# A change to a kernel

A Trainium2 kernel in raw Bass for eight cores. Each change is traced through the code before it is run; then its result is given, and at the end why.

## The inputs

From the reference program:

~~~python
D_MODEL = 1024
BATCH = 1
SEQ = 128
DEPTH = 1
DEC_BATCH = 1
DEC_SEQ = 2048
PAST_LEN = 256
GRID_W = 64
CHUNK = 128
D_A = 1024
H_A = 4
DH_A = D_A // H_A
D_B = 1024
G_B = 4
DG_B = D_B // G_B
N_IF = 2 * 2 * H_A
N_IN = 5 * D_A + N_IF + 3 * D_B + 2 * D_MODEL
EPS = 1e-6
kernel_name = "hybrid_mlstm_gmlp_diffusion_step"
_drawn_inputs = setup_inputs
def setup_inputs(seed: int = 0) -> dict:
    key = jax.random.key(seed)
    ks = jax.random.split(key, 20)
    nrm = lambda k, shape, s: jax.random.normal(k, shape, jnp.float32) * s
    f_bias = jnp.linspace(3.0, 6.0, H_A, dtype=jnp.float32)
    b_if = jnp.stack([nrm(ks[9], (DEPTH, 2, H_A), 0.1),
                      f_bias + nrm(ks[10], (DEPTH, 2, H_A), 0.1)], axis=2)
    return {
        "x_prompt": nrm(ks[0], (BATCH, SEQ, D_MODEL), 1.0),
        "x_sample": nrm(ks[1], (DEC_BATCH, DEC_SEQ, D_MODEL), 1.0),
        "c": nrm(ks[2], (DEC_BATCH, D_MODEL), 1.0),
        "state_C": nrm(ks[3], (DEC_BATCH, DEPTH, 2, H_A, DH_A, DH_A), 0.5),
        "state_n": nrm(ks[4], (DEC_BATCH, DEPTH, 2, H_A, DH_A), 0.5),
        "state_m": nrm(ks[5], (DEC_BATCH, DEPTH, 2, H_A), 1.0),
        "c_ctx": nrm(ks[6], (D_MODEL,), 1.0),
        "norm_g": 1.0 + nrm(ks[7], (DEPTH, D_MODEL), 0.02),
        "w_ada": nrm(ks[8], (DEPTH, D_MODEL, 3 * D_MODEL), 0.5 * D_MODEL ** -0.5),
        "b_ada": nrm(ks[11], (DEPTH, 3 * D_MODEL), 0.02),
        "w_in": nrm(ks[12], (DEPTH, D_MODEL, N_IN), D_MODEL ** -0.5),
        "b_if": b_if,
        "g_sgu": 1.0 + nrm(ks[13], (DEPTH, D_B), 0.02),
        "w_s": nrm(ks[14], (DEPTH, G_B, CHUNK, CHUNK), CHUNK ** -0.5),
        "b_s": 1.0 + nrm(ks[15], (DEPTH, G_B, CHUNK), 0.1),
        "w_proj_a": nrm(ks[16], (DEPTH, D_A, D_MODEL), D_A ** -0.5),
        "w_proj_b": nrm(ks[17], (DEPTH, D_B, D_MODEL), D_B ** -0.5),
        "w_out": nrm(ks[18], (DEPTH, D_MODEL, D_MODEL), D_MODEL ** -0.5),
        "norm_f": 1.0 + nrm(ks[19], (D_MODEL,), 0.02),
    }
def setup_inputs(seed=0):
    import zlib
    import numpy as np
    out = dict(_drawn_inputs(seed))
    spreads = {}
    factors = {'state_C': 8.0,
     'state_n': 4.378,
     'state_m': 6.591,
     'g_sgu': 8.0,
     'b_s': 4.942,
     'norm_f': 2.84}
    for name, (base, spread) in spreads.items():
        noise = np.random.default_rng([zlib.crc32(name.encode()), seed]).standard_normal(out[name].shape)
        drawn = base * np.exp(spread * noise) if base else spread * noise
        out[name] = __import__('jax').numpy.asarray(drawn.astype(out[name].dtype))
    for name, factor in factors.items():
        out[name] = (out[name] * factor).astype(out[name].dtype)
    return out
~~~

## The kernel

This version passes the check below. Parts that the changes do not touch are left out, as marked.

~~~python
from contextlib import ExitStack
import numpy as np
import concourse.bass as bass
from concourse import mybir
F32 = mybir.dt.float32
F32R = mybir.dt.float32r
ALU = mybir.AluOpType
ACT = mybir.ActivationFunctionType
AX = mybir.AxisListType
CORES = 8
P = 128
D = 1024
KT = D // P
H = 4
DH = D // H
# ... lines 16 to 18 left out
N_IF = 4 * H
LAT = 16
OWNC = LAT // CORES
OWN = OWNC * P
CTXO = P // CORES
TOK = CTXO + OWN
REM = LAT - OWNC
NCH = 1 + OWNC + REM
HO = TOK + P
NU = 2 + REM // 2
PAIRS = KT // 2
PER_PAIR = 4
MOD_UNITS = PAIRS * PER_PAIR
EPS = 1e-6
# ... lines 33 to 41 left out
PASSES = ((1, 0), (0, 1), (0, 0))
class Step:
    def __init__(self, kind, j, g, units, i):
        self.kind, self.j, self.g, self.units, self.i, self.p = kind, j, g, units, i, i % 2
def make_steps():
# ... lines 47 to 53 left out
    for kind, j in order:
        n = 4 if kind == "kv" else 2
        units = list(range(unit, unit + n))
# ... lines 57 to 60 left out
STEPS, UNITS = make_steps()
# ... lines 62 to 73 left out
FIRST_PART = [s for s in STEPS if FIRST["q"] <= s.i < FIRST["kv"]]
SPILL = {n: (OUT_TO[s.kind], (n - (s.kind in ("z", "zb"))) % 3) for n, s in enumerate(FIRST_PART) if s.kind in OUT_TO}
BY_ACT = ("q", "o", "u", "ga", "gb")
def spills_before(slot, n):
    return sum(m < n and at == slot for m, (_, at) in SPILL.items())
def staged_before(n, by_act):
    return sum((s.kind in BY_ACT) == by_act for s in FIRST_PART[:n])
HOOKS = {i: [] for i in range(len(STEPS) + 1)}
MID = {LATE + 5: [("mix", k) for k in range(4)]}
for _at, _name, _arg in [
        (5, "mix", 4), (5, "mix", 5), (5, "mix", 6), (5, "mix", 7), (6, "scores", 0), (7, "heads", 0), (8, "turn", 0), (8, "scores", 1), (9, "heads", 1),
        (10, "turn", 1), (10, "scores", 2), (10, "cscores", 0), (11, "heads", 2), (12, "turn", 2), (12, "scores", 3), (12, "cden", 0),
        (13, "heads", 3), (14, "turn", 3), (14, "cheads", 0), (15, "ckeys", 0), (16, "cstate", 0)]:
    HOOKS[LATE + _at].append((_name, _arg))
# ... lines 88 to 95 stand in the diff
_at = 0
for _name, _n in (("ident", P), ("ones", P), ("sum_parts", 2), ("b_ada", 3 * KT), ("norm_g", KT), ("upto", 2 * P), ("role", 2 * REM * H),
                  ("rolemask", 2 * REM * H), ("cmask", 2 * CTXO), ("cupto", 2 * CTXO), ("pair_if", N_IF), ("b_if", N_IF), ("m0", 2 * H),
                  ("g_sgu", KT), ("norm_f", KT)):
    CONST[_name] = (_at, _at + _n)
    _at += _n
N_CONST = _at
N_FIRST = CONST["norm_g"][1]
def build(nc):
# ... lines 105 to 129 left out
    def sem(name):
        return top.enter_context(nc.semaphore(name))
    def sb(stack, name, shape, dt=F32):
        return stack.enter_context(nc.sbuf_tensor(name, shape, dt))
    with top:
# ... lines 135 to 152 left out
        modT = sb(top, "modT", [P, 3 * KT, 2])
        modA = sb(top, "modA", [P, KT, 2])
        rcol = sb(top, "rcol", [P, 4 + 3])
        neghalf = sb(top, "neghalf", [P, 1])
# ... lines 157 to 171 left out
        ident, ones, pair_if, sum_parts = (const(n) for n in ("ident", "ones", "pair_if", "sum_parts"))
# ... lines 173 to 176 left out
        b_ada, norm_g, g_sgu, norm_f = (const(n) for n in ("b_ada", "norm_g", "g_sgu", "norm_f"))
# ... lines 178 to 219 left out
        yT, uz, yblo = same_place(late, ("yT", [P, KT, TOK], F32), ("uz", [P, KT, TOK], F32), ("yblo", [P, KT, TOK], F32R))
        mg_sum, mglo = raw_and_part(late, "mglo", [P, KT, TOK])
        ga_ring = [sb(late, f"ga_ring{s}", [P, 2, TOK]) for s in range(2)]
        haT, yalo = raw_and_part(late, "yalo", [P, KT, TOK])
        ybhi, mghi, vb = same_place(late, ("ybhi", [P, KT, TOK], F32R), ("mghi", [P, KT, TOK], F32R), ("vb", [P, OWNC + 1, D], F32))
# ... lines 225 to 236 left out
        zs = [sb(late, f"zs{s}", [P, 2, TOK]) for s in range(2)]
        vss = sb(late, "vss", [P, 2, OWNC + 1])
# ... lines 239 to 250 left out
        yacc = sb(late, "yacc", [P, 2, TOK])
# ... lines 252 to 254 left out
        xown = qT
        late.close()
        blk = [top.enter_context(nc.psum_tensor(f"blk{p}", [P, 2, 512], F32)) for p in range(2)]
        side01 = top.enter_context(nc.psum_tensor("side01", [P, 2, 512], F32))
        side2 = top.enter_context(nc.psum_tensor("side2", [P, 512], F32))
        side3 = top.enter_context(nc.psum_tensor("side3", [P, 512], F32))
        side = [side01[:, 0, :], side01[:, 1, :], side2[:, :], side3[:, :]]
# ... lines 262 to 264 left out
        w_hi, w_split, w_used = sem("w_hi"), sem("w_split"), sem("w_used")
# ... lines 266 to 284 left out
        late_loaded = {n: sem(f"late_{n}") for n in ("small", "q", "o", "u", "gb", "xown")}
# ... lines 286 to 298 left out
        y_made, ysq_made, y_step, ysum, ycol, yms, ypow, ydiag, ybcast, y_scaled, y_stored = (
            sem(n) for n in ("y_made", "ysq_made", "y_step", "ysum", "ycol", "yms", "ypow", "ydiag", "ybcast", "y_scaled", "y_stored"))
        y_half, y_weighted = sem("y_half"), sem("y_weighted")
        def w_raw(n):
            return wraw_end[:, :] if SLOT[n] == RING - 1 else wraw[:, SLOT[n], :]
        def w_part(r, n):
            if SLOT[n] == RING - 1:
                return (whi_end, wlo_end)[r][:, :]
            return (whi, wlo)[r][:, SLOT[n], :]
# ... lines 308 to 323 left out
        def roots(u):
            at = 2 * (u % 2) if u else 4
# ... lines 326 to 331 left out
        STEP_OF = [0, 1] + [3 + (u - 2) * 9 // 4 for u in range(2, NU)]
# ... lines 333 to 339 left out
        for n, (first, last) in enumerate(MODULATED):
            at = STEP_OF[last] + 3
# ... lines 342 to 350 left out
        GROUPED = [(0, 3, 1)] + [(3 + at, min(4, REM - at), 1 + min(at + 4, REM)) for at in range(0, REM, 4)]
# ... lines 352 to 367 left out
        def block_done(eng, s):
            if s.kind == "kv" and s.g < GROUPS - 1:
                eng.wait_ge(kv_done, s.j * (GROUPS - 1) + s.g + 1)
            else:
                eng.wait_ge(w_used, s.units[-1] + 1)
# ... lines 373 to 381 left out
        with nc.Block() as block:
            @block.sync
            def _(sp):
# ... lines 385 to 433 left out
                for f in range(0, KT, 2):
                    sp.wait_ge(y_scaled, f // 2 + 1)
                    sp.dma_start(y_out[:, f:f + 2, :], yT[:, f:f + 2, :]).then_inc(y_stored, 16)
                sp.wait_ge(y_stored, 16 * KT // 2)
            @block.gpsimd
            def _(pool):
                nc.gpsimd.memset(neghalf[:, :], -0.5).then_inc(half_made, 1)
# ... lines 441 to 443 left out
                def tree(u):
                    nonlocal steps_of_tree
                    pool.wait_ge(sq_done, u)
                    if u == 1:
                        sq = h_raw(0, 1)
                        part = [sq[:, 0:n, :] for n in (4, 2, 1)], [sq[:, n:2 * n, :] for n in (4, 2, 1)]
                    else:
                        sq = h_raw(0, u).rearrange("p c k t -> p c (k t)")
                        part = [sq[:, :, 0:n * P] for n in (4, 2, 1)], [sq[:, :, n * P:2 * n * P] for n in (4, 2, 1)]
# ... lines 453 to 460 left out
                def power(u):
                    pool.wait_ge(ms_done, u + 1)
                    if u:
                        nc.gpsimd.tensor_tensor(roots(u), roots(u), neghalf[:, 0:1].broadcast_to([P, len(token_tiles(u))]), ALU.pow).then_inc(pow_done, 1)
# ... lines 465 to 488 left out
                pool.wait_ge(w_used, STEPS[LAST_KV].units[-1] + 1)
# ... lines 490 to 494 left out
                def after(step):
                    pool.wait_ge(w_used, STEPS[LATE + step].units[-1] + 1)
# ... lines 497 to 509 left out
                nc.gpsimd.tensor_tensor(vss[:, 1, :], vss[:, 1, :], neghalf[:, 0:1].broadcast_to([P, OWNC + 1]),
                                        ALU.pow).then_inc(vpow_done, 1)
# ... lines 512 to 524 left out
                pool.dma_start(xown[:, :, :], x_own).then_inc(late_loaded["xown"], 16)
                y_steps = 0
                def sum_squares(j):
                    nonlocal y_steps
                    pool.wait_ge(ysq_made, j + 1)
                    op = nc.gpsimd.tensor_tensor(yacc[:, min(j, 1), :], zs[j % 2][:, 0, :], zs[j % 2][:, 1, :], ALU.add)
                    if j:
# ... lines 532 to 534 left out
                        op = nc.gpsimd.tensor_tensor(yacc[:, 0, :], yacc[:, 0, :], yacc[:, 1, :], ALU.add)
                    op.then_inc(ysum, 1)
                    pool.wait_ge(ysum, j + 1)
                for h in range(H):
                    if h < 2:
                        pool.wait_ge(mg32, h + 1)
                        pool.dma_start(ga_ring[h][:, :, :], own_d[3][:, 2 * h + 4:2 * h + 6, :]).then_inc(ga_loaded[h], 16)
                    if h == 3:
                        sum_squares(0)
                        sum_squares(1)
                    if h == 0:
# ... lines 546 to 554 stand in the diff
                def split(n):
                    act.wait_ge(w_loaded[SLOT[n]], 16 * SLOT[:n + 1].count(SLOT[n]))
                    nc.scalar.activation(w_part(0, n), w_raw(n), ACT.Copy).then_inc(w_hi, 1)
                def square(u):
                    act.wait_ge(x_loaded[u if u < 2 else 2 + u % 2], 16 if u < 2 else 32 * (u // 2))
                    nc.scalar.activation(h_raw(0, u), raw_x(u), ACT.Square).then_inc(sq_done if u else first_sq, 1)
                def modulate(n, half):
# ... lines 562 to 566 left out
                    for k in HALVES[half]:
                        h32 = hrem_raw[1][:, 2 * (first - 2):2 * (last - 1), k, :] if n else hown_raw[1][:, k, TOK:HO]
                        done = nc.scalar.activation(h32, h32, ACT.Identity, bias=modT[:, shift_of(k), r:r + 1], scale=modA[:, k, r:r + 1])
                    done.then_inc(h32_done, 1)
                def high(n, c):
                    act.wait_ge(h32_done, 2 * (n + 1))
                    nc.scalar.activation(chunk_part(0, c), chunk_raw(1, c), ACT.Copy).then_inc(hhi_done, 1)
                def high_pair(j):
                    act.wait_ge(pair32, j + 1)
                    two = slice(2 * j, 2 * j + 2)
                    nc.scalar.activation(hown[0][:, two, 0:TOK], hown_raw[1][:, two, 0:TOK], ACT.Copy).then_inc(pair_hi, 1)
                def evacuate(s):
                    b = blk[s.p]
                    n = s.i - FIRST["q"]
                    if s.kind in BY_ACT + ("z", "zb"):
                        block_done(act, s)
                        if spills_before(n % 3, n):
                            act.wait_ge(spilled[n % 3], 16 * spills_before(n % 3, n))
                        if s.kind in ("q", "u"):
                            nc.scalar.activation(stage[n % 3], b[:, :, 0:TOK], ACT.Copy,
                                                 scale=DH ** -0.5 if s.kind == "q" else 1.0).then_inc(stage_act, 1)
                        else:
                            nc.scalar.activation(stage[n % 3], b[:, :, 0:TOK], ACT.Sigmoid).then_inc(stage_act if s.kind in BY_ACT else z_sig, 1)
                    elif s.kind == "kv":
                        block_done(act, s)
                        for c in range(2):
                            m = chunk_number(s, c)
                            if m == 0:
                                act.wait_ge(chain, 22)
                            if m >= SLOTS:
                                act.wait_ge(own_done, (m - SLOTS) // 2 + 1)
                            nc.scalar.activation(kslot[m % SLOTS][0], b[:, c, 0:DH], ACT.Copy,
                                                 scale=ew[:, 2 * s.g + c, s.j:s.j + 1])
                            nc.scalar.activation(vslot[m % SLOTS][0][:, 0:DH], b[:, c, DH:2 * DH], ACT.Copy).then_inc(kv_hi, 1)
                    elif s.kind == "kT":
                        block_done(act, s)
                        nc.scalar.activation(kT[:, 2 * s.j:2 * s.j + 2, :], b[:, :, 0:NK], ACT.Copy).then_inc(kT_made, 1)
                    elif s.kind == "vb":
                        block_done(act, s)
                        cols = slice(s.j * DH, (s.j + 1) * DH)
                        nc.scalar.activation(vb[:, 0:2, cols], b[:, 0, :].rearrange("p (c n) -> p c n", c=2), ACT.Copy)
                        nc.scalar.activation(vb[:, 2, cols], b[:, 1, 0:DH], ACT.Copy).then_inc(vb_made, 1)
                    elif s.kind == "pa":
                        act.wait_ge(mg32, s.j + 1)
                        nc.scalar.activation(mghi[:, 2 * s.j:2 * s.j + 2, :], mg_sum[:, 2 * s.j:2 * s.j + 2, :], ACT.Copy).then_inc(mg_hi, 1)
                    elif s.kind == "out":
                        if s.j >= 2:
                            act.wait_ge(ysum, s.j - 1)
                        if s.j < 3:
# ... lines 616 to 624 stand in the diff
                        for d in range(2):
                            act.wait_ge(g_made, 2 * h + d + 1)
                            nc.scalar.activation(sc[:, d, :], Gb[:, d, :], ACT.Exp, bias=MS[:, d * H + h:d * H + h + 1],
                                                 scale=-1.0).then_inc(sc_made, 1)
                        for d in range(2):
                            act.wait_ge(arg_made, 2 * h + d + 1)
                            cut = P if d else 2 * P
                            for c, (lo, hi) in enumerate(((0, cut), (cut, 3 * P))):
                                last = nc.scalar.activation(pr[:, d, lo:hi], pr[:, d, lo:hi], ACT.Exp, bias=X[:, d, 1 + c, h:h + 1])
# ... lines 634 to 637 left out
                    elif name == "mix" and arg == KT - 1:
                        act.wait_ge(yb32, KT)
                        nc.scalar.activation(ybhi[:, :, :], uz[:, :, :], ACT.Copy).then_inc(yb_hi, 1)
                def high_ya(n):
                    lo, hi = YA_TILES[n]
                    act.wait_ge(ya32, n + 1)
                    nc.scalar.activation(yahi[:, lo:hi, :], haT[:, lo:hi, :], ACT.Copy).then_inc(ya_hi, 1)
# ... lines 645 to 655 left out
                nc.scalar.activation(few_if[0], wif, ACT.Copy).then_inc(wif_hi, 1)
# ... lines 657 to 663 left out
                for s in STEPS:
# ... lines 665 to 667 left out
                    if i == CH:
                        act.wait_ge(chain, 2)
                        nc.scalar.activation(AB, AB, ACT.Exp, scale=-1.0).then_inc(chain, 1)
# ... lines 671 to 676 left out
                    for at, n in enumerate(ahead(s)):
                        split(n)
                        if at == 0:
                            for u in SQUARED_AT[i]:
                                square(u)
                            for part in MODULATED_AT[i]:
                                modulate(*part)
                    for part in HIGH_AT[i]:
                        high(*part)
                    if i == LATE + 3:
                        act.wait_ge(em_arg, 1)
                        nc.scalar.activation(em[:, :, :, :], em[:, :, :, :], ACT.Exp, scale=-1.0).then_inc(em_made, 1)
                    if i == LATE + 4:
                        act.wait_ge(cem_arg, 1)
                        nc.scalar.activation(cem[:, :, :], cem[:, :, :], ACT.Exp, scale=-1.0).then_inc(cem_made, 1)
                    if i == FIRST["kT"]:
                        act.wait_ge(vb_made, 4)
                        for c in range(OWNC + 1):
                            if c:
                                act.wait_ge(vss_done, c)
# ... lines 697 to 707 stand in the diff
                def take(b):
                    if uses[b]:
                        pe.wait_ge(side_read[b], uses[b])
                    elif b < 2:
                        pe.wait_ge(s_made, H * GROUPS)
# ... lines 713 to 717 left out
                    return side[b]
                def full(inst, b):
                    inst.then_inc(side_full[b], 1)
                def mod_products(m):
                    j, uu = m // PER_PAIR, m % PER_PAIR
                    pe.wait_ge(m_loaded[m], 16)
                    if uu == 0 and j >= 2:
                        pe.wait_ge(rows_taken, j - 1)
                    half, cols = uu % 2, slice((uu // 2) * DH, (uu // 2 + 1) * DH)
                    for k in range(4):
                        q = 32 * k
                        last = nc.tensor.matmul(blk[1][q:q + 32, j % 2, cols], csil[:, 4 * half + k, :], w_mod_at(m)[:, k * DH:(k + 1) * DH],
                                                start=(half == 0), stop=(half == 1), tile_position=(0, q))
                    last.then_inc(m_used, 1)
                def first_products(s, K):
                    uu, k = K // 4, K % 4
                    n = s.units[uu]
                    for f in range(2):
                        for q, (l, r) in enumerate(PASSES):
# ... lines 737 to 752 stand in the diff
                        pe.wait_ge(*block_read(STEPS[s.i - 2]))
                    if s.kind == "kv":
                        if s.j == 0:
                            pe.wait_ge(h_ready, 1 + 2 * s.g + 2)
                        for uu, n in enumerate(s.units):
                            if s.g == 0:
                                pe.wait_ge(w_split, n + 1)
                            for c in range(2):
                                for k in range(2):
                                    K = 2 * uu + k
                                    for q, (l, r) in enumerate(PASSES):
                                        last = nc.tensor.matmul(b[:, c, :], hrem[l][:, 2 * s.g + c, K, :],
                                                                w_part(r, n)[:, k * 512:(k + 1) * 512],
                                                                start=(K == 0 and q == 0), stop=(K == KT - 1 and q == 2))
                            if s.g == GROUPS - 1 and uu < 3:
                                last.then_inc(w_used, 1)
                        last.then_inc(w_used if s.g == GROUPS - 1 else kv_done, 1)
                    elif s.kind in ("v", "vb"):
                        for c in range(OWNC + 1):
                            lo = CTXO + c * P
                            out = b[:, c // 2, (c % 2) * DH:(c % 2 + 1) * DH]
                            for uu, n in enumerate(s.units):
                                pe.wait_ge(w_split, n + 1)
                                for k in range(4):
                                    K = 4 * uu + k
                                    for q, (l, r) in enumerate(PASSES):
                                        last = nc.tensor.matmul(out, hown[l][:, K, lo:lo + P], w_part(r, n)[:, k * DH:(k + 1) * DH],
                                                                start=(K == 0 and q == 0), stop=(K == KT - 1 and q == 2))
                                if c == OWNC:
                                    last.then_inc(w_used, 1)
                            if c == 0:
                                for name, arg in MID.get(s.i, []):
                                    hook(name, arg)
                    else:
                        src, lo, hi = {"kT": (hown, CTXO, HO), "pb": ((ybhi, yblo), 0, TOK), "pa": ((yahi, yalo), 0, TOK),
                                       "out": ((mghi, mglo), 0, TOK)}.get(s.kind, (hown, 0, TOK))
# ... lines 789 to 795 stand in the diff
                            if uu:
                                for u in between:
                                    spread(u)
                            for f in range(2):
                                for k in range(4):
                                    K = 4 * uu + k
                                    if s.kind == "pa" and s.j == 0 and f == 0 and K in [lo for lo, _ in YA_TILES]:
                                        pe.wait_ge(ya_made, [lo for lo, _ in YA_TILES].index(K) + 1)
                                    if s.kind == "out" and s.j == 0 and f == 0 and K % 2 == 0:
                                        pe.wait_ge(mg_made, K // 2 + 1)
                                    for q, (l, r) in enumerate(PASSES):
                                        last = nc.tensor.matmul(b[:, f, 0:hi - lo], w_part(l, n)[:, k * DH + f * P:k * DH + (f + 1) * P],
                                                                src[r][:, K, lo:hi], start=(K == 0 and q == 0), stop=(K == KT - 1 and q == 2))
# ... lines 809 to 815 left out
                def sum_squares(u):
# ... lines 817 to 822 left out
                    bank = norm_bank(u)
                    for t, (lo, hi) in enumerate(token_tiles(u)):
                        part = h_raw(0, u)[:, t, 0, :] if u >= 2 else h_raw(0, u)[:, 0, lo:hi]
                        last = nc.tensor.matmul(bank[0:hi - lo, t:t + 1], part, ones[:, 0:1], start=True, stop=True)
                    last.then_inc(ss_done, 1)
                def spread(u):
                    pe.wait_ge(diag_done, u + 1)
                    bank = norm_bank(u)
# ... lines 831 to 834 left out
                def gates(n):
                    first, chunks, units = GROUPED[n]
                    w = chunks * P
                    if n == 0:
                        pe.wait_ge(h_ready, units)
                        pe.wait_ge(wif_split, 1)
                        pe.wait_ge(mod_made, PAIRS)
                        for K in range(KT):
                            at = 2 * N_IF * K
# ... lines 844 to 855 left out
                def turn_gates(n):
                    first, chunks, _ = GROUPED[n]
# ... lines 858 to 999 left out
                pe.wait_ge(w_split, 1)
# ... lines 1001 to 1003 left out
                for K in range(1, KT):
                    if K % 2 == 0:
                        pe.wait_ge(pair_ready, K // 2 + 1)
                    if K == 4:
                        last.then_inc(w_used, 1)
                        pe.wait_ge(w_split, 2)
                    last = first_products(q0, K)
                last.then_inc(w_used, 1)
                for s in STEPS:
# ... lines 1013 to 1030 left out
                    if i == CH + 1:
                        pe.wait_ge(chain, 14)
                        nc.tensor.transpose(side[3][0:4 * H, 0:P], MX[:, :], ident).then_inc(chain, 1)
                    if i == CH + 2:
                        pe.wait_ge(chain, 17)
                        nc.tensor.matmul(side[3][:, P:P + 4 * H], ones[0:4 * H, :], mrow[:, 1:1 + 4 * H], start=True, stop=True).then_inc(chain, 1)
# ... lines 1037 to 1039 left out
                    if i == t0:
                        own_state(STEPS[i - 1])
                        out = take(3)
                        for d in range(2):
                            for c in range(OWNC):
                                last = nc.tensor.transpose(out[0:H, d * OWN + c * P:d * OWN + (c + 1) * P], X[:, d, 1 + c, :], ident)
                        full(last, 3)
                    if i == t0 + 2:
                        out = take(3)
                        pe.wait_ge(cm_made, 1)
                        for d in range(2):
                            for c in range(OWNC):
                                last = nc.tensor.transpose(out[:, (d * OWNC + c) * H:(d * OWNC + c + 1) * H], CM[:, d, c * P:(c + 1) * P], ident[0:H, 0:H])
                        full(last, 3)
                        out = take(2)
                        full(nc.tensor.transpose(out[:, 0:P], cA[:, :, :].rearrange("p d t -> p (d t)"), ident), 2)
                    if i == t0 + 3:
                        out = take(3)
                        pe.wait_ge(cg_made, 1)
                        nc.tensor.matmul(out[:, 0:P], ones, cdiag[:, :], start=True, stop=True)
# ... lines 1060 to 1077 stand in the diff
                chained = 0
                def then(inst):
                    nonlocal chained
                    chained += 1
                    inst.then_inc(dve_step, 1)
                    dve.wait_ge(dve_step, chained)
# ... lines 1084 to 1086 left out
                def filled(b):
                    uses[b] += 1
                    dve.wait_ge(side_full[b], uses[b])
                    return side[b]
                def split(n):
                    dve.wait_ge(w_hi, n + 1)
                    nc.vector.tensor_tensor(w_part(1, n), w_raw(n), w_part(0, n).bitcast(F32), ALU.subtract).then_inc(w_split, 1)
                def mean_square(u):
                    dve.wait_ge(ss_done, u + 1)
                    bank = norm_bank(u)
                    if u:
                        nc.vector.tensor_scalar(roots(u), bank[:, 0:len(token_tiles(u))], 1.0 / D, EPS, ALU.mult, ALU.add).then_inc(ms_done, 1)
# ... lines 1099 to 1111 left out
                def scale(u):
                    dve.wait_ge(bcast_done, u + 1)
                    bank = norm_bank(u)
# ... lines 1115 to 1119 left out
                def first_squares():
                    sq = h_raw(0, 0)
                    dve.wait_ge(first_sq, 1)
                    for n, half in enumerate((4, 2, 1)):
                        nc.vector.tensor_tensor(sq[:, 0:half, :], sq[:, 0:half, :], sq[:, half:2 * half, :], ALU.add).then_inc(first_tree, 1)
                        dve.wait_ge(first_tree, n + 1)
                def take_rows(j):
# ... lines 1127 to 1129 left out
                    nc.vector.tensor_copy(mod_rows[:, j % 2, :], blk[1][:, j % 2, :]).then_inc(rows_taken, 1)
                def make_mod(j):
                    four, two = slice(4 * j, 4 * j + 4), slice(2 * j, 2 * j + 2)
# ... lines 1133 to 1135 left out
                    nc.vector.scalar_tensor_tensor(out=modA[:, two, :], in0=modT[:, 4 * j + 2:4 * j + 4, :], scalar=1.0,
                                                   in1=norm_g[:, two].unsqueeze(2).broadcast_to([P, 2, 2]),
                                                   op0=ALU.add, op1=ALU.mult).then_inc(mod_made, 1)
# ... lines 1139 to 1148 left out
                def low_pair(j):
                    two = slice(2 * j, 2 * j + 2)
# ... lines 1151 to 1158 left out
                def evacuate(s):
                    b = blk[s.p]
                    two = slice(2 * s.j, 2 * s.j + 2)
                    if s.kind in ("z", "zb"):
                        n = s.i - FIRST["q"]
                        dve.wait_ge(z_sig, sum(t.kind in ("z", "zb") for t in FIRST_PART[:n + 1]))
                        dve.wait_ge(*block_read(STEPS[s.i - 1]))
                        then(nc.vector.tensor_tensor(stage[n % 3], stage[n % 3], b[:, :, 0:TOK], ALU.mult))
                        nc.vector.tensor_tensor(stage[(n - 1) % 3], stage[(n - 1) % 3], stage[n % 3], ALU.mult).then_inc(stage_dve, 1)
                    elif s.kind == "kv":
                        for c in range(2):
# ... lines 1170 to 1173 left out
                            nc.vector.tensor_tensor(vslot[m % SLOTS][1][:, 0:DH], b[:, c, DH:2 * DH],
                                                    vslot[m % SLOTS][0][:, 0:DH].bitcast(F32), ALU.subtract).then_inc(kv_lo, 1)
                    elif s.kind == "v":
                        block_done(dve, s)
                        nc.vector.tensor_copy(vN[:, 0:2, s.j, 0:DH], b[:, 0, :].rearrange("p (c n) -> p c n", c=2))
                        nc.vector.tensor_copy(vN[:, 2, s.j, 0:DH], b[:, 1, 0:DH]).then_inc(v_made, 1)
                    elif s.kind == "pb":
                        block_done(dve, s)
                        if s.j == 0:
                            dve.wait_ge(late_loaded["gb"], 16)
                        nc.vector.tensor_tensor(mg_sum[:, two, :], mg_sum[:, two, :], b[:, :, 0:TOK], ALU.mult).then_inc(pb_made, 1)
                    elif s.kind == "pa":
                        block_done(dve, s)
                        ga = ga_ring[s.j % 2][:, :, :]
                        dve.wait_ge(ga_loaded[s.j % 2], 16 * (s.j // 2 + 1))
                        then(nc.vector.tensor_tensor(ga, ga, b[:, :, 0:TOK], ALU.mult))
                        if s.j == 0:
# ... lines 1191 to 1212 stand in the diff
                    nc.vector.tensor_tensor(mglo[:, two, :], mg_sum[:, two, :], mghi[:, two, :].bitcast(F32), ALU.subtract).then_inc(mg_made, 1)
                def state_start(h):
                    dve.wait_ge(s_loaded[h % 2], 16 * (h // 2 + 1))
                    for d in range(2):
                        last = nc.vector.tensor_scalar(state[h % 2][:, d, :, :], state[h % 2][:, d, :, :],
                                                       EXs[:, d * H + h:d * H + h + 1], None, ALU.mult)
                    last.then_inc(s_init, 1)
                def state_add(s):
# ... lines 1221 to 1230 left out
                    nc.vector.scalar_tensor_tensor(out=st[:, 1, :, :], in0=side01[:, :, 0:DE], scalar=role[:, 1, 2 * s.g, 0:1],
                                                   in1=st[:, 1, :, :], op0=ALU.mult, op1=ALU.add).then_inc(s_made, 1)
# ... lines 1233 to 1274 left out
                def chain_maxima():
                    dve.wait_ge(chain, 15)
                    link(nc.vector.tensor_reduce(mrow[:, 0:1], side[3][0:4 * H, 0:P], AX.X, ALU.max), 16)
                    nc.vector.tensor_scalar(mrow[:, 1:1 + 4 * H], ident[0:4 * H, 0:4 * H], mrow[:, 0:1], None, ALU.mult).then_inc(chain, 1)
# ... lines 1279 to 1286 left out
                def chain_slots():
# ... lines 1288 to 1293 left out
                    nc.vector.tensor_tensor(ew[:, :, :], EXr[:, 0, :, :], EXr[:, 1, :, :], ALU.add).then_inc(chain, 1)
# ... lines 1295 to 1318 left out
                def own_stabilisers():
# ... lines 1320 to 1325 left out
                    nc.vector.tensor_tensor(em[:, :, :, :], em[:, :, :, :], BT[:, 0, :, 1:1 + OWNC, :], ALU.add).then_inc(em_arg, 1)
# ... lines 1327 to 1329 left out
                    nc.vector.tensor_scalar(cdiag[:, :], ident, cgm[:, 0:1], None, ALU.mult).then_inc(cg_made, 1)
                def context_stabilisers():
# ... lines 1332 to 1334 left out
                    nc.vector.tensor_tensor(flat, cG[:, :, :].rearrange("p d t -> p (d t)"), got[:, P:2 * P], ALU.add).then_inc(cem_arg, 1)
# ... lines 1336 to 1346 left out
                def hook(name, arg):
# ... lines 1348 to 1374 left out
                    elif name == "heads":
# ... lines 1376 to 1380 left out
                        for t in range(OWNC):
                            nc.vector.tensor_scalar(hn[:, t, :], nums[2 * t][:, 0:DH], den[:, 2 * t, 0:1], None, ALU.mult).then_inc(side_read[2 * t], 1)
                        for t in range(OWNC):
                            dve.wait_ge(side_read[2 * t], uses[2 * t])
                            nc.vector.scalar_tensor_tensor(out=hn[:, t, :], in0=nums[2 * t + 1][:, 0:DH], scalar=den[:, 2 * t + 1, 0:1],
                                                           in1=hn[:, t, :], op0=ALU.mult, op1=ALU.add).then_inc(side_read[2 * t + 1], 1)
# ... lines 1387 to 1396 left out
                    elif name == "mix":
# ... lines 1398 to 1403 left out
                        nc.vector.scalar_tensor_tensor(out=mixt, in0=got[:, 0:TOK], scalar=g_sgu[:, k:k + 1], in1=bsr[:, k // HT, :],
                                                       op0=ALU.mult, op1=ALU.add).then_inc(side_read[k % 4], 1)
# ... lines 1406 to 1422 left out
                    elif name == "cden":
# ... lines 1424 to 1432 left out
                        nc.vector.tensor_tensor(cps[:, :, :], cP[:, 0:H, :], cP[:, H:2 * H, :], ALU.add).then_inc(cps_made, 1)
                    elif name == "cheads":
                        nc.vector.tensor_tensor(haT[:, :, 0:CTXO], filled(3)[:, 0:KT * CTXO].rearrange("p (k t) -> p k t", k=KT),
                                                gateA[:, :, 0:CTXO], ALU.mult).then_inc(side_read[3], 1)
# ... lines 1437 to 1444 left out
                    elif name == "gate_turn":
                        parts = filled(2)[:, 0:2 * KT].rearrange("p (k j) -> p k j", j=2)
                        nc.vector.tensor_tensor(modT[:, 2 * KT:, :], parts, b_ada[:, 2 * KT:].unsqueeze(2).broadcast_to([P, KT, 2]),
                                                ALU.add).then_inc(side_read[2], 1)
# ... lines 1449 to 1462 left out
                def low_ya(n):
                    lo, hi = YA_TILES[n]
                    dve.sem_inc(ya32, 1)
                    dve.wait_ge(ya_hi, n + 1)
                    nc.vector.tensor_tensor(yalo[:, lo:hi, :], haT[:, lo:hi, :], yahi[:, lo:hi, :].bitcast(F32), ALU.subtract).then_inc(ya_made, 1)
# ... lines 1468 to 1500 left out
                for s in STEPS:
# ... lines 1502 to 1508 left out
                    for n in GATES_AT[i - 1] if i else []:
# ... lines 1510 to 1514 left out
                        nc.vector.tensor_copy(if_rows[0:parts, 0:w], side[1][0:parts, 0:w]).then_inc(rows_copied, 1)
# ... lines 1516 to 1545 left out
                    for k, n in enumerate(ahead(s)):
# ... lines 1547 to 1550 left out
                    for u in SCALED_AT[i]:
                        scale(u)
                    if i == FIRST["kv"]:
                        chain_slots()
                    for c in LOW_AT[i]:
                        low(c)
                    if i == LATE + 4:
                        dve.wait_ge(vss_done, OWNC + 1)
# ... lines 1559 to 1578 stand in the diff
def head_order(core):
    return [(core // 2 + h) % H for h in range(H)]
def by_head(w, lo, axis, order):
    at = lo + (np.array(order)[:, None] * DH + np.arange(DH)).ravel()
    return np.take(w, at, axis=axis)
def lay_units(w_in, w_pa, w_pb, w_out, order):
# ... lines 1585 to 1589 left out
    for s in STEPS:
        if s.g:
            continue
        if s.kind == "kv":
            t = np.concatenate([tiles(mine["kT"], s.j * DH, DH), tiles(mine["v"], s.j * DH, DH)], axis=2)
# ... lines 1595 to 1605 left out
        for uu in range(PER_PAIR):
# ... lines 1607 to 1621 left out
    before = np.arange(REM) < core * OWNC
# ... lines 1623 to 1628 left out
def kernel(x_prompt, x_sample, c, state_C, state_n, state_m, c_ctx, norm_g, w_ada, b_ada, w_in, b_if,
# ... lines 1630 to 1655 left out
    in_maps, units = [], {}
    for core in range(CORES):
        order = head_order(core)
        if core % 2 == 0:
            units = {"w_units": lay_units(f(w_in)[0], f(w_proj_a)[0], f(w_proj_b)[0], f(w_out)[0], order)}
# ... lines 1661 to 1688 left out
~~~

## The check

Each version is built for the chip and then run in the instruction-level simulator with its race detector on. The run must end, and the outputs must be finite and agree with the reference within bounds. A version can fail by a data race, a semaphore race, a deadlock, NaN or inf, wrong values, a read of memory that it has not written, or a refusal by the build. The simulator fills memory that was never written with NaN and refuses most reads of bytes that still belong to an earlier tile.

## Change 1, to the kernel above

~~~diff
--- before.py
+++ after.py
@@ -88,8 +88,9 @@
 HOOKS[LAST_KV - 2].append(("gate_half", 0))
 HOOKS[LAST_KV - 1].append(("gate_half", 1))
 HOOKS[LAST_KV].append(("gate_turn", 0))
-Y_TILES = ((0, P), (P, 2 * P), (2 * P, TOK))
+Y_TILES = ((0, CTXO), (CTXO, CTXO + P), (CTXO + P, TOK))
 Y_BANKS = (2, 0, 1)
+Y_PARTS = ((0, CTXO + P, (0, 1)), (CTXO + P, TOK, (2,)))
 YA_AFTER = (("cheads", 0),)
 YA_TILES = ((0, 8),)
 CONST = {}
@@ -546,9 +547,12 @@
                         pool.wait_ge(cst_copied, 1)
                         pool.dma_start(state_out, Sh[0][:, :, :, :]).then_inc(cst_stored, 16)
                 sum_squares(2)
-                pool.wait_ge(yms, 1)
-                nc.gpsimd.tensor_tensor(vss[:, 0, 0:2], vss[:, 0, 0:2], neghalf[:, 0:1].broadcast_to([P, 2]), ALU.pow)
-                nc.gpsimd.tensor_tensor(vss[0:CTXO, 0, 2:3], vss[0:CTXO, 0, 2:3], neghalf[0:CTXO, 0:1], ALU.pow).then_inc(ypow, 1)
+                for part, (_, _, at) in enumerate(Y_PARTS):
+                    pool.wait_ge(yms, part + 1)
+                    for t in at:
+                        w = Y_TILES[t][1] - Y_TILES[t][0]
+                        last = nc.gpsimd.tensor_tensor(vss[0:w, 0, t:t + 1], vss[0:w, 0, t:t + 1], neghalf[0:w, 0:1], ALU.pow)
+                    last.then_inc(ypow, 1)
                 pool.wait_ge(cst_stored, 16)
             @block.scalar
             def _(act):
@@ -616,9 +620,23 @@
                             act.wait_ge(y_made, s.j + 1)
                             nc.scalar.activation(zs[s.j % 2][:, :, :], yT[:, 2 * s.j:2 * s.j + 2, :], ACT.Square).then_inc(ysq_made, 1)
                         else:
-                            for f in range(2):
-                                act.wait_ge(y_made, s.j + f + 1)
-                                nc.scalar.activation(zs[1][:, f, :], yT[:, 2 * s.j + f, :], ACT.Square).then_inc(ysq_made, 1)
+                            n = 0
+                            for lo, hi, _ in Y_PARTS:
+                                for f in range(2):
+                                    act.wait_ge(y_made, s.j + n + 1)
+                                    nc.scalar.activation(zs[1][:, f, lo:hi], yT[:, 2 * s.j + f, lo:hi], ACT.Square).then_inc(ysq_made, 1)
+                                    for ft in ((0, 1), (2, 3, 4), (5,), ())[n]:
+                                        if ft == 0:
+                                            act.wait_ge(ysq_made, 3)
+                                        weighted(ft)
+                                    n += 1
+                            act.wait_ge(ysq_made, 7)
+                            weighted(6)
+                            weighted(7)
+                def weighted(ft):
+                    last = nc.scalar.activation(yT[:, ft, :], yT[:, ft, :], ACT.Copy, scale=norm_f[:, ft:ft + 1])
+                    if ft % 2:
+                        last.then_inc(y_weighted, 1)
                 def hook(name, arg):
                     if name == "scores":
                         h = arg
@@ -697,11 +715,6 @@
                             nc.scalar.activation(wss[:, :, :].rearrange("p g t -> p (g t)")[:, 0:D], vb[:, c, :], ACT.Square,
                                                  accum_out=vss[:, 0, c:c + 1]).then_inc(vss_done, 1)
                 evacuate(STEPS[-1])
-                act.wait_ge(ysq_made, 5)
-                for ft in range(KT):
-                    last = nc.scalar.activation(yT[:, ft, :], yT[:, ft, :], ACT.Copy, scale=norm_f[:, ft:ft + 1])
-                    if ft % 2:
-                        last.then_inc(y_weighted, 1)
             @block.tensor
             def _(pe):
                 uses = [0] * 4
@@ -737,16 +750,31 @@
                             last = nc.tensor.matmul(blk[s.p][:, f, 0:TOK], w_part(l, n)[:, k * DH + f * P:k * DH + (f + 1) * P],
                                                     hown[r][:, K, 0:TOK], start=(K == 0 and q == 0), stop=(K == KT - 1 and q == 2))
                     return last
-                def last_products(s):
-                    for f in range(2):
-                        for uu, n in enumerate(s.units):
-                            pe.wait_ge(w_split, n + 1)
-                            for k in range(4):
-                                K = 4 * uu + k
-                                for q, (l, r) in enumerate(PASSES):
-                                    last = nc.tensor.matmul(blk[s.p][:, f, 0:TOK], w_part(l, n)[:, k * DH + f * P:k * DH + (f + 1) * P],
-                                                            (mghi, mglo)[r][:, K, :], start=(K == 0 and q == 0), stop=(K == KT - 1 and q == 2))
-                        last.then_inc(y_half, 1)
+                def last_products(s, lo, hi, f):
+                    for uu, n in enumerate(s.units):
+                        pe.wait_ge(w_split, n + 1)
+                        for k in range(4):
+                            K = 4 * uu + k
+                            for q, (l, r) in enumerate(PASSES):
+                                last = nc.tensor.matmul(blk[s.p][:, f, lo:hi], w_part(l, n)[:, k * DH + f * P:k * DH + (f + 1) * P],
+                                                        (mghi, mglo)[r][:, K, lo:hi], start=(K == 0 and q == 0), stop=(K == KT - 1 and q == 2))
+                    last.then_inc(y_half, 1)
+                def norm_sums(part):
+                    if part == 0:
+                        pe.wait_ge(ysum, 3)
+                    for n, squares in enumerate((yacc[:, 0, :], zs[1][:, 0, :], zs[1][:, 1, :])):
+                        if n:
+                            pe.wait_ge(ysq_made, 3 + 2 * part + n)
+                        for t in Y_PARTS[part][2]:
+                            lo, hi = Y_TILES[t]
+                            last = nc.tensor.matmul(sums[t][0:hi - lo, 0:1], squares[:, lo:hi], ones[:, 0:1], start=(n == 0), stop=(n == 2))
+                    last.then_inc(ycol, 1)
+                def norm_spread(part):
+                    pe.wait_ge(ydiag, part + 1)
+                    for t in Y_PARTS[part][2]:
+                        lo, hi = Y_TILES[t]
+                        last = nc.tensor.matmul(side[part][:, P + lo:P + hi], ones[0:hi - lo, :], yacc[0:hi - lo, 1, lo:hi], start=True, stop=True)
+                    last.then_inc(ybcast, 1)
                 def block_products(s, between):
                     b = blk[s.p]
                     if s.i >= 2:
@@ -789,7 +817,6 @@
                         if s.kind == "pb" and s.j == 0:
                             pe.wait_ge(yb_made, 1)
                         if s is STEPS[-1]:
-                            last_products(s)
                             return
                         for uu, n in enumerate(s.units):
                             pe.wait_ge(w_split, n + 1)
@@ -1060,18 +1087,17 @@
                         full(nc.tensor.matmul(out[:, P:2 * P], ones, cB[:, :, :].rearrange("p d t -> p (d t)"), start=True, stop=True), 3)
                     for name, arg in HOOKS[i]:
                         hook(name, arg)
+                end = STEPS[-1]
+                (lo_a, hi_a, _), (lo_b, hi_b, _) = Y_PARTS
+                last_products(end, lo_a, hi_a, 0)
+                last_products(end, lo_a, hi_a, 1)
+                last_products(end, lo_b, hi_b, 0)
                 sums = [take(b) for b in Y_BANKS]
-                pe.wait_ge(ysum, 3)
-                for n, part in enumerate((yacc[:, 0, :], zs[1][:, 0, :], zs[1][:, 1, :])):
-                    if n:
-                        pe.wait_ge(ysq_made, 3 + n)
-                    for t, (lo, hi) in enumerate(Y_TILES):
-                        last = nc.tensor.matmul(sums[t][0:hi - lo, 0:1], part[:, lo:hi], ones[:, 0:1], start=(n == 0), stop=(n == 2))
-                last.then_inc(ycol, 1)
-                pe.wait_ge(ydiag, 1)
-                for t, (lo, hi) in enumerate(Y_TILES):
-                    last = nc.tensor.matmul(sums[0][:, P + lo:P + hi], ones[0:hi - lo, :], yacc[0:hi - lo, 1, lo:hi], start=True, stop=True)
-                last.then_inc(ybcast, 1)
+                norm_sums(0)
+                last_products(end, lo_b, hi_b, 1)
+                norm_sums(1)
+                norm_spread(0)
+                norm_spread(1)
             @block.vector
             def _(dve):
                 uses = [0] * 4
@@ -1191,22 +1217,44 @@
                             dve.wait_ge(pb_made, 4)
                         nc.vector.tensor_tensor(mg_sum[:, two, :], mg_sum[:, two, :], ga, ALU.add).then_inc(mg32, 1)
                     elif s.kind == "out":
-                        if s.j < 3:
-                            block_done(dve, s)
+                        block_done(dve, s)
                         if s.j == 0:
                             dve.wait_ge(late_loaded["xown"], 16)
                         for f in range(2):
-                            ft = 2 * s.j + f
-                            if s.j == 3:
-                                dve.wait_ge(y_half, f + 1)
-                            for lo, hi, j in ((0, CTXO, 0), (CTXO, TOK, 1)):
-                                last = nc.vector.scalar_tensor_tensor(out=yT[:, ft, lo:hi], in0=b[:, f, lo:hi],
-                                                                      scalar=modT[:, 2 * KT + ft, j:j + 1], in1=xown[:, ft, lo:hi],
-                                                                      op0=ALU.mult, op1=ALU.add)
-                            if s.j == 3:
-                                last.then_inc(y_made, 1)
-                        if s.j < 3:
-                            last.then_inc(y_made, 1)
+                            last = y_tile(s, f, 0, TOK)
+                        last.then_inc(y_made, 1)
+                def y_tile(s, f, start, end):
+                    ft = 2 * s.j + f
+                    for lo, hi, j in ((0, CTXO, 0), (CTXO, TOK, 1)):
+                        lo, hi = max(lo, start), min(hi, end)
+                        if lo < hi:
+                            last = nc.vector.scalar_tensor_tensor(out=yT[:, ft, lo:hi], in0=blk[s.p][:, f, lo:hi],
+                                                                  scalar=modT[:, 2 * KT + ft, j:j + 1], in1=xown[:, ft, lo:hi],
+                                                                  op0=ALU.mult, op1=ALU.add)
+                    return last
+                def last_tile(part, f):
+                    dve.wait_ge(y_half, 2 * part + f + 1)
+                    y_tile(STEPS[-1], f, *Y_PARTS[part][:2]).then_inc(y_made, 1)
+                def norm_means(part):
+                    dve.wait_ge(ycol, part + 1)
+                    for t in Y_PARTS[part][2]:
+                        w = Y_TILES[t][1] - Y_TILES[t][0]
+                        last = nc.vector.tensor_scalar(vss[0:w, 0, t:t + 1], side[Y_BANKS[t]][0:w, 0:1], 1.0 / D, EPS, ALU.mult, ALU.add)
+                    last.then_inc(yms, 1)
+                def norm_diagonal(part):
+                    dve.wait_ge(ypow, part + 1)
+                    for t in Y_PARTS[part][2]:
+                        lo, hi = Y_TILES[t]
+                        last = nc.vector.tensor_scalar(yacc[0:hi - lo, 1, lo:hi], ident[0:hi - lo, 0:hi - lo], vss[0:hi - lo, 0, t:t + 1], None, ALU.mult)
+                    last.then_inc(ydiag, 1)
+                def norm_scale(part, n):
+                    lo, hi, _ = Y_PARTS[part]
+                    two = yT[:, 2 * n:2 * n + 2, lo:hi]
+                    dve.wait_ge(ybcast, part + 1)
+                    dve.wait_ge(y_weighted, n + 1)
+                    op = nc.vector.tensor_tensor(two, two, side[part][:, P + lo:P + hi].unsqueeze(1).broadcast_to([P, 2, hi - lo]), ALU.mult)
+                    if part:
+                        op.then_inc(y_scaled, 1)
                 def merged_low(s):
                     two = slice(2 * s.j, 2 * s.j + 2)
                     dve.wait_ge(mg_hi, s.j + 1)
@@ -1559,20 +1607,20 @@
                         nc.vector.tensor_scalar(vss[:, 1, :], vss[:, 0, :], 1.0 / D, EPS, ALU.mult, ALU.add).then_inc(vms_done, 1)
                     for name, arg in MID.get(i, []):
                         hook(name, arg)
-                evacuate(STEPS[-1])
-                dve.wait_ge(ycol, 1)
-                for t, (lo, hi) in enumerate(Y_TILES):
-                    last = nc.vector.tensor_scalar(vss[0:hi - lo, 0, t:t + 1], side[Y_BANKS[t]][0:hi - lo, 0:1], 1.0 / D, EPS, ALU.mult, ALU.add)
-                last.then_inc(yms, 1)
-                dve.wait_ge(ypow, 1)
-                for t, (lo, hi) in enumerate(Y_TILES):
-                    last = nc.vector.tensor_scalar(yacc[0:hi - lo, 1, lo:hi], ident[0:hi - lo, 0:hi - lo], vss[0:hi - lo, 0, t:t + 1], None, ALU.mult)
-                last.then_inc(ydiag, 1)
-                dve.wait_ge(ybcast, 1)
+                last_tile(0, 0)
+                last_tile(0, 1)
+                last_tile(1, 0)
+                norm_means(0)
+                last_tile(1, 1)
+                norm_diagonal(0)
+                norm_means(1)
+                norm_scale(0, 0)
+                norm_scale(0, 1)
+                norm_diagonal(1)
+                norm_scale(0, 2)
+                norm_scale(0, 3)
                 for n in range(KT // 2):
-                    two = yT[:, 2 * n:2 * n + 2, :]
-                    dve.wait_ge(y_weighted, n + 1)
-                    nc.vector.tensor_tensor(two, two, side[Y_BANKS[0]][:, P:P + TOK].unsqueeze(1).broadcast_to([P, 2, TOK]), ALU.mult).then_inc(y_scaled, 1)
+                    norm_scale(1, n)
         return nc
 def tiles(w, lo, n):
     return w[:, lo:lo + n].reshape(KT, P, n).transpose(1, 0, 2)
~~~

### Trace

1. The hunks, in order:
   - Constants: `Y_TILES` becomes (0,16),(16,144),(144,272). `Y_PARTS` is (0,144,(0,1)) and (144,272,(2,)). `Y_BANKS` stays (2,0,1).
   - Pool: the pow on `vss[:,0,:]` is done per part, with `yms` and `ypow` counting to 2.
   - ACT `out` j=3: four squares into `zs[1]`, interleaved with `weighted(ft)` on `yT`. The old weighting tail is removed.
   - PE: `last_products(s, lo, hi, f)`, `norm_sums` and `norm_spread` use `blk[p]`, side banks 0, 1, 2, `y_half`, `ycol`, `ybcast`. The call leaves `block_products`, and the PE tail is reordered.
   - DVE: `y_tile`, `last_tile`, `norm_means`, `norm_diagonal`, `norm_scale`, and a reordered tail.

2. Shapes. CTXO=16 and OWN=256, so TOK=272. The tiles are 16, 128 and 128 wide, and all fit 128 output partitions. `y_tile` for part 0 issues (0,16) and (16,144). For part 1 the first range becomes lo=144, hi=16 and is skipped; the second is (144,272), so `last` is always bound. All of `yT` columns 0..271 are written for ft 6 and 7.

3. Does `y_made` line up? Steps j=0,1,2 give 3. `last_tile` runs (0,0), (0,1), (1,0), (1,1), giving 4, 5, 6, 7. ACT waits `s.j + n + 1` = 4, 5, 6, 7 in the same part and f order. `y_half` on PE counts 1 to 4 in that order, and DVE waits `2 * part + f + 1` = 1, 2, 3, 4. The counts agree.

4. Is the weighting safe in place? `ysq_made` is 3 after j=2. `weighted(0)` waits for 3, so the squares of ft 0..5 have finished reading `yT`. The calls are 0,1 at n=0, then 2,3,4 at n=1, then 5 at n=2. ft 6 and 7 come after `act.wait_ge(ysq_made, 7)`, and 3+4=7. `y_weighted` rises at ft 1, 3, 5, 7 to 4. `norm_scale` waits n+1, so DVE never touches a pair before its weighting. The overwrite of `zs[1]` is covered by `act.wait_ge(ysum, s.j - 1)`, value 2, meaning the pool has finished reading `zs[1]` from j=1.

5. Norm sums. Part 0 waits `ysum` 3, then `ysq_made` 4 and 5; part 1 waits 6 and 7. Those are exactly the squares of f=0 and f=1 of that part. The accumulating groups are t=0 in side 2, t=1 in side 0 and t=2 in side 1. No two groups open together share a bank, so a `start` flag clears nothing that is live. While PE writes side 1 in `norm_sums(1)`, DVE may read sides 2 and 0 in `norm_means(0)`, which are different banks.

6. Norm spread. Part 0 writes side 0 columns 128..271 and part 1 writes side 1 columns 272..399, below 512. `ydiag` 1 follows `norm_means(0)` on DVE through `yms` and `ypow`, so the read of side 0 column 0 is over. `ydiag` 2 likewise follows the read of side 1. `norm_scale(0, ...)` reads side 0 while `norm_spread(1)` writes side 1; nothing is shared. The diagonals use `yacc[..,1,..]`, whose last pool use precedes `ysum` 3 and therefore `ypow`.

7. Can the tail deadlock? DVE's `last_tile(1, 1)` needs `y_half` 4. PE reaches it after `norm_sums(0)`, which needs `ysq_made` 5 and hence `y_made` 5, both ahead in DVE order. `norm_diagonal(0)` needs only pool part 0. `norm_spread(0)` needs `ydiag` 1. `norm_scale(0, 1)` needs `ybcast` 1 and `y_weighted` 2. Pool part 1 needs `yms` 2, issued before those scales. No cycle appears. `y_scaled` is incremented on part 1 only, after the part 0 scales in the strict DVE FIFO, so each store sees both parts.

8. Operands: `norm_scale` has one PSUM input and one SBUF input, pool reads only SBUF, and the K=16 spread starts at partition 0. The 16 and 128 row pow operations touch disjoint columns of `vss`. All legal.

9. Now the last block's own banks. `blk[p]` is [P, 2, 512] fp32, so index f is a whole 2 KiB bank. PE issues
   - `last_products(end, lo_a, hi_a, 0)`: bank f=0, columns 0..143, `y_half` 1
   - `last_products(end, lo_a, hi_a, 1)`: bank f=1, `y_half` 2
   - `last_products(end, lo_b, hi_b, 0)`: bank f=0 again, columns 144..271, `y_half` 3.

   After `y_half` 1, DVE's `last_tile(0, 0)` reads bank f=0 columns 0..143. Does anything hold PE's third call until that read ends? Inside the call the only wait is `pe.wait_ge(w_split, n + 1)`. Both units were already waited for in the first call, and the DVE splits that meet it come before `last_tile`. No `y_made` or `ysq_made` wait lies between. `take` and `norm_sums(0)` come only after the third call.

10. Is it harmless because the columns differ? The values would survive, as `start=True` clears only bits and part 0's group is closed. The Trainium skill's PSUM page says, however, that a TensorE write and a VectorE read in one bank and quadrant collide even at disjoint columns, and asks for a guard by bank. Both cover all 128 partitions. Only the duration of the f=1 products (24 matmuls) separates them; that is timing, not an order.

11. The same question for bank f=1: the fourth call writes it after `norm_sums(0)`, which waited for `ysq_made` 5, following `y_made` 5 and the read in `last_tile(0, 1)`. That one is ordered. The replaced code gave each f one pass over its bank, so it never returned to a bank being read.

12. Weighing: counts, shapes, weighting and side banks hold. The single fault is the unordered return to bank f=0 against `last_tile(0, 0)`. An ordering check by bank should report it. A check that compares only bytes or actual overlap in time could miss it, since the f=1 products probably outlast the two DVE operations. The forecast is a PSUM bank conflict.

Verdict before the run: it fails with a data race (chance of passing: 36 in 100).

### Result

The version failed with a data race.

~~~text
PsumBankConflict: PSUM bank conflict (core 0): PE WRITE(blk1) and the earlier DVE READ(blk1) both use PSUM bank 2, partitions 0-31, and nothing orders them: the earlier instruction is DVE instruction #665 and engine PE is only synchronized with DVE instructions through #659.
Prior Instruction I-7836 : DVE TensorScalarPtr out=[dt.float32@yT_set+1648:[[2176, 128], [1, 128]]] in=[dt.float32@blk1_set+16:[[1024, 128], [1, 128]], dt.float32@modT_set+45:[[48, 128], [1, 1]], dt.float32@qT_set+1648:[[2176, 128], [1, 128]]] op0=AluOpType.mult reverse0=False op1=AluOpType.add reverse1=False apply_transpose=False is_tensor_scalar_addr=False is_scalar_tensor_tensor=True is_tensor_tensor_scan=False negate_second_output=False  update:S[y_made]++1
Current Instruction I-6505 :  PE Matmult out=[dt.float32@blk1_set+144:[[1024, 128], [1, 128]]] in=[dt.float32r@mghi_set+144:[[2176, 128], [1, 128]], dt.float32r@wlo_set+4096:[[5120, 128], [1, 128]]] start_tensor_calc=True stop_tensor_calc=False tile_size=(128, 128) tile_position=(0, 0) 
~~~

## Trying a fix

Step 9 found it. I-7836 is `last_tile(0, 0)` reading `blk1` columns 16 to 143; I-6505 is the third `last_products` call, writing f=0 from column 144. Bank 2 is that f=0 half. PE is synchronized only through DVE #659, short of #665; `y_made` 4 must precede that call.

~~~diff
--- before.py
+++ after.py
@@ -1092,4 +1092,5 @@
                 last_products(end, lo_a, hi_a, 0)
                 last_products(end, lo_a, hi_a, 1)
+                pe.wait_ge(y_made, end.j + 1)
                 last_products(end, lo_b, hi_b, 0)
                 sums = [take(b) for b in Y_BANKS]
~~~

`end.j` is 3, so PE waits for `y_made` 4, which the last read of `last_tile(0, 0)` raises. That read needs only `y_half` 1, issued two calls earlier, so no cycle arises. Later increments come from the same DVE stream, after the counted ones, so the extra waiter is safe. The fourth call stays ordered through `ysq_made` 5. The remaining risk is a second fault in the reordered tail, hidden by this stop. Chance of passing: 88 in 100.

The patched version passed the check.

The run confirms that `pe.wait_ge(y_made, end.j + 1)` orders the reported pair and that the check found no second fault behind it; the patched version was not run on a chip. It cures the fault and keeps the split. PE gives up only the freedom to start the third call before that DVE read ends. A wait for `ysq_made` 4 would order it too, but would also wait for ACT's square.

## Why change 1 failed

The deciding rule is in the message and in the Trainium skill's PSUM page: two engines on one bank × quadrant must be ordered, whatever the columns. Before the change each f was finished in one pass, so PE never came back to a bank of the last block that DVE might still be reading.

On a chip the page's hardware error needs overlap in time. The 24 f=1 matmuls stand between and likely outlast the short DVE operations, but nothing guarantees that. Harm is therefore possible, not certain (not run).

The trace in hindsight. The forecast was right. Step 9 decided it and step 10 supplied the bank rule. Step 12's doubt that a check "could miss it" is settled: the checker reports the missing order without needing matching bytes. Step 9's words that the DVE splits "come before `last_tile`" rest partly on left-out lines, as the body of the `ahead(s)` loop is not printed. Its claim that both units were waited for in the first call is printed and suffices for the race. Step 11's order for bank f=1 holds, and the patched version passed without a further wait before the fourth call.

To carry over. When a PSUM result is split by columns and finished in several passes, check per bank and 32-partition quadrant, not per column, that the writing engine's return is ordered after the other engine's read of the earlier part.
